# A change to a kernel

A Trainium2 kernel in raw Bass. Each change is traced through the code before it is run; then its result is given, and at the end why.

## The inputs

From the reference program:

~~~python
D_MODEL = 2048
BATCH = 1
SEQ = 256
DEPTH = 2
DEC_BATCH = 8
DEC_SEQ = 4
PAST_LEN = 2048
PAGE_SIZE = 128
N_MIXERS = 2
N_A_LAYERS = (DEPTH + 1) // 2
N_B_LAYERS = DEPTH // 2
A_HEADS = 8
A_DK = D_MODEL // (2 * A_HEADS)
A_DV = D_MODEL // A_HEADS
A_CHUNK = 64
B_EXPAND = 2
B_DINNER = B_EXPAND * D_MODEL
B_HEADDIM = 64
B_HEADS = B_DINNER // B_HEADDIM
B_GROUPS = 8
B_DSTATE = 128
B_DCONV = 4
B_CONV_DIM = B_DINNER + 2 * B_GROUPS * B_DSTATE
B_CHUNK = 128
D_FF = 5632
FFN_CONV = 3
EPS = 1e-6
kernel_name = 'hybrid_mlstm_mamba2_convffn_step'
F32 = jnp.float32
_drawn_inputs = setup_inputs
def setup_inputs(seed: int = 0) -> dict:
    key = jax.random.key(seed)
    ks = iter(jax.random.split(key, 48))
    def nrm(shape, scale):
        return scale * jax.random.normal(next(ks), shape, F32)
    a_cols = 2 * A_HEADS * A_DK + 2 * A_HEADS * A_DV + 2 * A_HEADS
    b_cols = B_DINNER + B_CONV_DIM + B_HEADS
    i_bias = nrm((N_A_LAYERS, A_HEADS), 0.1)
    f_bias = jnp.linspace(3.0, 6.0, A_HEADS, dtype=F32)[None] + nrm((N_A_LAYERS, A_HEADS), 0.1)
    dt0 = jnp.exp(jax.random.uniform(next(ks), (N_B_LAYERS, B_HEADS), F32, math.log(1e-3), math.log(1e-1)))
    b_dt_bias = dt0 + jnp.log(-jnp.expm1(-dt0))
    b_A_log = jnp.log(jax.random.uniform(next(ks), (N_B_LAYERS, B_HEADS), F32, 1.0, 16.0))
    return {
        'x_prompt': nrm((BATCH, SEQ, D_MODEL), 1.0),
        'x_sample': nrm((DEC_BATCH, DEC_SEQ, D_MODEL), 1.0),
        'state_mlstm_C': nrm((N_A_LAYERS, DEC_BATCH, A_HEADS, A_DK, A_DV), 0.3),
        'state_mlstm_n': nrm((N_A_LAYERS, DEC_BATCH, A_HEADS, A_DK), 0.3),
        'state_mlstm_m': nrm((N_A_LAYERS, DEC_BATCH, A_HEADS), 1.0),
        'state_ssm': nrm((N_B_LAYERS, DEC_BATCH, B_HEADS, B_HEADDIM, B_DSTATE), 0.5),
        'state_ssm_conv': nrm((N_B_LAYERS, DEC_BATCH, B_DCONV - 1, B_CONV_DIM), 1.0),
        'state_ffn_conv': nrm((DEPTH, DEC_BATCH, FFN_CONV - 1, 2 * D_FF), 1.0),
        'norm_mix': 1.0 + nrm((DEPTH, D_MODEL), 0.05),
        'norm_ffn': 1.0 + nrm((DEPTH, D_MODEL), 0.05),
        'norm_final': 1.0 + nrm((D_MODEL,), 0.05),
        'a_w_in': nrm((N_A_LAYERS, D_MODEL, a_cols), D_MODEL ** -0.5),
        'a_b_if': jnp.concatenate([i_bias, f_bias], axis=-1),
        'a_w_out': nrm((N_A_LAYERS, A_HEADS * A_DV, D_MODEL), (A_HEADS * A_DV) ** -0.5),
        'b_w_in': nrm((N_B_LAYERS, D_MODEL, b_cols), D_MODEL ** -0.5),
        'b_conv_w': nrm((N_B_LAYERS, B_DCONV, B_CONV_DIM), B_DCONV ** -0.5),
        'b_conv_b': nrm((N_B_LAYERS, B_CONV_DIM), 0.02),
        'b_dt_bias': b_dt_bias,
        'b_A_log': b_A_log,
        'b_D': 1.0 + nrm((N_B_LAYERS, B_HEADS), 0.1),
        'b_norm_w': 1.0 + nrm((N_B_LAYERS, B_DINNER), 0.05),
        'b_w_out': nrm((N_B_LAYERS, B_DINNER, D_MODEL), B_DINNER ** -0.5),
        'f_w_up': nrm((DEPTH, D_MODEL, 2 * D_FF), D_MODEL ** -0.5),
        'f_conv_w': nrm((DEPTH, FFN_CONV, 2 * D_FF), FFN_CONV ** -0.5),
        'f_conv_b': nrm((DEPTH, 2 * D_FF), 0.02),
        'f_w_down': nrm((DEPTH, D_FF, D_MODEL), D_FF ** -0.5),
    }
def setup_inputs(seed=0):
    import zlib
    import numpy as np
    out = dict(_drawn_inputs(seed))
    spreads = {}
    factors = {'f_conv_b': 3.875}
    for name, (base, spread) in spreads.items():
        noise = np.random.default_rng([zlib.crc32(name.encode()), seed]).standard_normal(out[name].shape)
        drawn = base * np.exp(spread * noise) if base else spread * noise
        out[name] = __import__('jax').numpy.asarray(drawn.astype(out[name].dtype))
    for name, factor in factors.items():
        out[name] = (out[name] * factor).astype(out[name].dtype)
    return out
~~~

## The kernel

This version passes the check below. Parts that the changes do not touch are left out, as marked.

~~~python
from contextlib import ExitStack
import numpy as np
import concourse.bass as bass
from concourse import mybir
F32 = mybir.dt.float32
F32R = mybir.dt.float32r
ACT = mybir.ActivationFunctionType
ALU = mybir.AluOpType
P = 128
D_MODEL = 2048
KT = D_MODEL // P
TP, NB, SL = 256, 8, 4
TS = NB * SL
T = TP + TS
A_HEADS, A_DK, A_DV = 8, 128, 256
# ... lines 16 to 18 left out
FT = D_FF // P
FH = FT // 2
# ... lines 21 to 26 stand in the diff
C_AOUT = C_AIN + 6 * A_HEADS
C_F0 = C_AOUT + KT
C_FHALF = 2 * FH + 2 * KT
C_BGATE = C_F0 + 2 * C_FHALF
C_BIN = C_BGATE + 1
C_PART = KT // 2
# ... lines 33 to 37 left out
N_FHALF = 2 * FH + KT
N_BIN = N_F0 + 2 * N_FHALF + 1
# ... lines 40 to 45 left out
ED_BIN = ED_F0 + 2 * KT
ED_F1 = ED_BIN + 4 * KT
def b_place(u, p):
    if not u.terms and u.base in (0, B_GROUPS - 1):
        return 0 if u.base == 0 else 12
    return 4 if p == 1 else 8
class Count:
    def __init__(self, base, *terms):
        self.base, self.terms = base, terms
    def plus(self, n):
        return Count(self.base + n, *self.terms)
    def times(self, n):
        return Count(self.base * n, *[(r, s * n) for r, s in self.terms])
    def add(self, reg, step):
        if isinstance(reg, int):
            return Count(self.base + reg * step, *self.terms)
        return Count(self.base, *self.terms, (reg, step))
    def half(self):
        return Count(self.base // 2, *[(r, s // 2) for r, s in self.terms])
    @property
    def value(self):
        v = self.base
        for r, s in self.terms:
            v = r * s + v
        return v
def wait(eng, sem, count):
    if isinstance(count, int):
        count = Count(count)
    if count.base <= 0:
        return
    eng.wait_ge(sem, count.value)
FIRST_DOWN = ((0, 0), (1, 0), (0, 1), (1, 1), (2, 0), (2, 1), (3, 0), (3, 1))
DOWN = ((0, 0), (0, 1), (1, 0), (1, 1), (2, 0), (2, 1), (3, 0), (3, 1))
class Own:
    def __init__(self, eng, sem):
        self.eng, self.sem, self.n = eng, sem, 0
    def mark(self, ins):
        ins.then_inc(self.sem, 1)
        self.n += 1
    def sync(self):
        wait(self.eng, self.sem, self.n)
# ... lines 87 to 89 left out
def trunk(nc, d, o):
    with ExitStack() as ctx:
        def sb(name, shape, dt=F32, stack=ctx):
            return stack.enter_context(nc.sbuf_tensor(name, shape, dt))
        def sem(name):
# ... lines 95 to 98 left out
        w_raw = sb("w_raw", [P, 2, CH])
        w_hi = sb("w_hi", [P, 2, CH], F32R)
        w_lo = sb("w_lo", [P, 2, CH], F32R)
# ... lines 102 to 145 left out
        with ExitStack() as st:
            act_hi = sb("act_hi", [P, FH, T], F32R, st)
            act_lo = sb("act_lo", [P, FH, T], F32R, st)
# ... lines 149 to 152 left out
            f_act = sb("f_act", [P, 2, T], F32, st)
# ... lines 154 to 189 left out
        b_cm = b_rows[:, 1, :].rearrange("p (b x) -> p b x", x=TS + SL)
        b_cm_of = [b_rows[:, 1, TS * b:TS * (b + 1)] for b in range(NB)]
        b_ys = b_rows[:, 2, 0:P]
        b_th = work[:, :, :].rearrange("p a t -> p (a t)")[:, 0:BP]
# ... lines 194 to 201 stand in the diff
        act_own, dve_own, pool_own, pool_passed, pe_passed = map(sem, (
            "act_own", "dve_own", "pool_own", "pool_passed", "pe_passed"))
        squared, sq_added, mean_ready, var_ready, root_ready = map(sem, (
            "squared", "sq_added", "mean_ready", "var_ready", "root_ready"))
        hn_hi_ready, hn_lo_ready, rstd_ready = map(sem, (
            "hn_hi_ready", "hn_lo_ready", "rstd_ready"))
        a_n_in, ga_exp, ga_onep, ga_ln, ga_logs, ga_rows, ga_turned, ga_done = map(sem, (
            "a_n_in", "ga_exp", "ga_onep", "ga_ln", "ga_logs", "ga_rows", "ga_turned", "ga_done"))
        a_sel_ready, a_scores, a_kv0, a_dlog, a_dexp, a_kv0_tok, a_probs, a_v1, a_v1_tok, a_vmask = map(sem, (
            "a_sel_ready", "a_scores", "a_kv0", "a_dlog", "a_dexp", "a_kv0_tok", "a_probs", "a_v1", "a_v1_tok",
            "a_vmask"))
        a_num, a_htmp, a_hhi, a_hlo, a_cupd, a_cadd, a_cp_ready = map(sem, (
            "a_num", "a_htmp", "a_hhi", "a_hlo", "a_cupd", "a_cadd", "a_cp_ready"))
        a_c_in, a_c_out = [sem("a_c_in0"), sem("a_c_in1")], [sem("a_c_out0"), sem("a_c_out1")]
        picks_ready = sem("picks_ready")
        a_cp_out, a_nm_out, a_steps, a_otanh, a_klow, a_yraw, a_ysr, ga_high, ga_low = map(sem, (
            "a_cp_out", "a_nm_out", "a_steps", "a_otanh", "a_klow", "a_yraw", "a_ysr", "ga_high", "ga_low"))
        f_old_in, f_prefix, f_tap0, f_tap1, f_conved, f_gated, f_silu, f_prod, f_ahi, f_alo, f_kept, f_new_out = map(sem, (
            "f_old_in", "f_prefix", "f_tap0", "f_tap1", "f_conved", "f_gated", "f_silu", "f_prod", "f_ahi", "f_alo",
            "f_kept", "f_new_out"))
        gb_exp, gb_onep, gb_ln, gb_logs, gb_rows, gb_turned, gb_done, gb_high, gb_low = map(sem, (
            "gb_exp", "gb_onep", "gb_ln", "gb_logs", "gb_rows", "gb_turned", "gb_done", "gb_high", "gb_low"))
        b_old_in, b_prefix, b_tap0, b_taps, b_conved, b_tanh, b_silu, b_kept, b_new_out, b_ztanh, b_zready = map(sem, (
            "b_old_in", "b_prefix", "b_tap0", "b_taps", "b_conved", "b_tanh", "b_silu", "b_kept", "b_new_out",
            "b_ztanh", "b_zready"))
        b_cbx, b_cbx_out, b_xt_out, b_xs, b_xs_out, b_bmask, b_selr, b_rowsr, b_dlog, b_dexp, b_wts, b_xwr = map(sem, (
            "b_cbx", "b_cbx_out", "b_xt_out", "b_xs", "b_xs_out", "b_bmask", "b_selr", "b_rowsr", "b_dlog", "b_dexp",
            "b_wts", "b_xwr"))
        gb_faded, gb_spread, b_cmr, b_yraw, b_ysr, b_gsum = map(sem, (
            "gb_faded", "gb_spread", "b_cmr", "b_yraw", "b_ysr", "b_gsum"))
        b_yst, b_decayed, b_sadd, b_spr, b_yg, b_gsq, b_gms, b_gvar, b_groot, b_gn, b_ghi, b_glo = map(sem, (
            "b_yst", "b_decayed", "b_sadd", "b_spr", "b_yg", "b_gsq", "b_gms", "b_gvar", "b_groot", "b_gn", "b_ghi",
            "b_glo"))
        b_s_in, b_sT_in, b_s_out, b_sp_out, b_steps, b_xhigh, b_xlow, b_blow = map(sem, (
            "b_s_in", "b_sT_in", "b_s_out", "b_sp_out", "b_steps", "b_xhigh", "b_xlow", "b_blow"))
        def packed(ap):
            return ap[:, TP:T].rearrange("p (b l) -> p b l", l=SL)
        def f_samples(ap):
            return ap[:, TP + 2:FP].rearrange("p (b l) -> p b l", l=SL + 2)
# ... lines 241 to 247 left out
        N_CONSTS = 16 * len(CONSTS)
        block = ctx.enter_context(nc.Block())
# ... lines 250 to 256 stand in the diff
            for n in range(4):
                sp.dma_start(x[:, 4 * n:4 * n + 4, :], d["x"][:, 4 * n:4 * n + 4, :]).then_inc(x_in[n], 16)
            load(Count(1), d["wa_in"][0], CH)
            for tile, name in CONSTS:
                sp.dma_start(tile[:], d[name]).then_inc(consts_in, 16)
            sp.dma_start(a_n[:], d["a_n"]).then_inc(a_n_in, 16)
# ... lines 263 to 296 left out
            b_in(Count(7), Count(C_BIN + 86))
            b_out(Count(2), Count(C_BIN + 96))
            b_out(Count(3), Count(C_BIN + 104))
            ffn(C_F1, d["wf_up1"], d["wf_down1"])
# ... lines 301 to 309 stand in the diff
                    end = last and k == len(tiles) - 1
# ... lines 311 to 316 stand in the diff
                return nc.tensor.matmul(out, lhs, rhs, start=start, stop=stop, skip_group_check=True)
            def project(c, taken, bank):
                wait(pe, proj_taken, taken)
                gemm(c, bank, hn_hi, hn_lo, range(KT))
            def norm(k):
                wait(pe, sq_added, KT * (k + 1))
                mm(ps[:, M0, 0:T], mean_mat[:], sumsq[:]).then_inc(mean_ready, 1)
# ... lines 324 to 336 left out
            def a_mix(u, p, j):
                q, k, v0, v1 = (a_io[:, p, n, :] for n in range(4))
                if j == 0:
                    wait(pe, a_sel_ready, u.plus(1))
                    wait(pe, proj_taken, u.times(6).plus(1 + 4))
# ... lines 342 to 410 left out
            def out_chunk(c, n0, m, added, hi, lo, tiles, ready=None, ready_at=None):
                for e in range(2):
                    wait(pe, res_added, added.plus(e - 3))
                    gemm(c, (n0 + 2 * m + e) % 4, hi, lo, tiles, at=8 * e, done=e == 1,
                         each=(lambda k: wait(pe, ready, ready_at[k])) if ready is not None and e == 0 else None)
# ... lines 416 to 425 left out
            out_part(Count(C_AOUT + C_PART), N_AOUT, Count(KT), a_out_hi, a_out_lo, range(8, KT), a_hlo, range(9, KT + 1))
            def ffn(layer, c0, n0, ea0, ed0, k):
                def up_four(h, i, first=False):
                    for j in range(4):
# ... lines 430 to 435 stand in the diff
                            gemm(c, bank, hn_hi, hn_lo, range(KT))
                def down_four(h, i, order):
                    for n, (j, q) in enumerate(order):
                        if q == 0:
                            wait(pe, res_added, Count(ed0 + j - 3).add(h, KT).add(i, 4))
                        elif order is FIRST_DOWN and j == 0:
                            wait(pe, f_alo, Count(layer * FT + FH).add(h, FH))
                        gemm(Count(c0 + 2 * FH + n).add(h, C_FHALF).add(i, 8), (n0 + 2 * FH + j) % 4,
                             act_hi, act_lo, range(q * FH // 2, (q + 1) * FH // 2), q == 0, q == 1)
                def half(h, done):
                    with pe.Fori(0, FH // 2 - done) as i:
                        up_four(h, i if done == 0 else i + done)
                    wait(pe, f_alo, Count(layer * FT + FH // 2).add(h, FH))
# ... lines 449 to 530 left out
            def b_group(u, p, c, mixed):
                for j in range(10):
                    wait(pe, proj_taken, u.times(10).plus(EA_BIN + j - 3))
                    gemm(c.plus(j), (N_BIN + 10 * p + j) % 4, hn_hi, hn_lo, range(KT))
                    if mixed is not None:
# ... lines 536 to 538 left out
                        b_mix(mixed, 1 - p, j)
                    elif j == 9:
                        gate_columns_b()
            b_out = b_out_hi, b_out_lo
# ... lines 543 to 552 stand in the diff
                if j < C_PART:
                    out_chunk(Count(C_BIN + 96 + j), N_BIN, j, Count(ED_BIN + 2 * KT + 2 * j), *b_out, range(4, 12),
# ... lines 555 to 559 left out
            norm(4)
        @block.scalar
# ... lines 562 to 571 stand in the diff
            def input_high(k, t):
                A(hn_hi[:, t, :], x[:, t, :], ACT.Copy, scale=norm_w[:, k, t:t + 1] if isinstance(t, int)
                  else norm_w[:, k, bass.ds(t, 1)]).then_inc(hn_hi_ready, 1)
            def new_tile(buf, t, added, sq, k):
                wait(act, res_added, added)
                wait(act, sq_added, sq.plus(-1))
                A(work[:, buf, :], x[:, t.value, :], ACT.Square).then_inc(squared, 1)
# ... lines 579 to 614 stand in the diff
                    act.wait_ge(proj_taken, 1)
                    A(a_rows[0:8, 0, :], a_rows[0:8, 0, :], ACT.Identity, bias=a_small[:, 0:1])
# ... lines 617 to 622 left out
                if j == 4:
# ... lines 624 to 629 left out
                    A(a_two[0:8, 0, T:T + TS], a_rows[0:8, 8, TP:T], ACT.Copy).then_inc(ga_high, 1)
            def gate_columns():
                act.wait_ge(ga_turned, 1)
                cols = ps[:, M1, 0:48].rearrange("p (n b h) -> p n h b", n=2, b=3)
                A(a_acol[:, :, 0:2], cols[:, 0, :, 0:2], ACT.Copy)
                A(a_wcol[:, :, 0:2], cols[:, 1, :, 0:2], ACT.Copy)
                A(a_acol[0:TS, :, 2], cols[0:TS, 0, :, 2], ACT.Copy)
                A(a_wcol[0:TS, :, 2], cols[0:TS, 1, :, 2], ACT.Copy).then_inc(ga_done, 1)
                act.wait_ge(ga_done, 1)
            def a_post(u, p, j):
                if j >= 4:
                    wait(act, proj_taken, u.times(6).plus(1 + j + 1))
                    A(a_io[:, p, j, :], a_io[:, p, j, :], ACT.Tanh, scale=0.5).then_inc(a_otanh, 1)
            def a_mix(u, p, j):
                h = u.value
                if j == 1:
# ... lines 646 to 656 left out
                    A(a_vt[0:TS, 2, 0:P], ps[0:TS, M3, 2 * P:3 * P], ACT.Copy).then_inc(a_kv0_tok, 1)
# ... lines 658 to 667 left out
                if j == 3:
                    for e in range(2):
                        wait(act, a_htmp, u.times(2).plus(e + 1))
                        A(a_out_hi[:, u.times(2).plus(e).value, :], a_h[:, e, :], ACT.Copy).then_inc(a_hhi, 1)
                if j == 4:
                    wait(act, a_cupd, u.times(4).plus(1))
                    wait(act, a_cp_out, u.times(16))
                    A(a_nnew[:, h, 0:1], ps[:, M3, A_DV:A_DV + 1], ACT.Copy)
                    A(a_cp[:], ps[:, M3, 0:A_DV], ACT.Copy).then_inc(a_cp_ready, 1)
            def a_head(u, p, mixed):
# ... lines 678 to 691 stand in the diff
                    a_head(Count(2 + n, (i, 2)), n, Count(1 + n, (i, 2)))
# ... lines 693 to 699 stand in the diff
                def half(h):
                    last = layer == 1 and h == 1
                    def pair(i, par, first_pair=False):
                        m = Count(first // 2 + par).add(h, FH).add(i, 2)
                        for j in range(2):
# ... lines 705 to 711 stand in the diff
                                wait(act, f_conved, m.times(2).plus(1 + 4 * (layer + 1)))
                                wait(act, f_alo, m.plus(-1))
                                gate, th = f_u[:, 2 * par, :], f_act[:, par, :]
                                A(th[:, 0:TP], gate[:, 0:TP], ACT.Tanh)
                                A(packed(th), f_samples(gate)[:, :, 0:SL], ACT.Tanh).then_inc(f_gated, 1)
                            wait(act, proj_taken, n.plus(ea0 + 1))
# ... lines 718 to 725 stand in the diff
                    with act.Fori(0, FH // 2 - (h == 0)) as i:
                        for par in range(2):
                            pair(i + 1 if h == 0 else i, par)
                    down(Count(c0 + 2 * FH).add(h, C_FHALF), Count(ed0).add(h, KT),
                         Count(KT * (k + 1)) if h == 1 else None, last, 2 if layer == 0 and h == 1 else None)
# ... lines 731 to 738 stand in the diff
                    own.link(A(b_rows[0:64, 1, :], b_rows[0:64, 1, :], ACT.Identity, bias=b_small[:, 0:1]))
                    A(b_amp[:], b_small[:, 1:2], ACT.Exp)
# ... lines 741 to 745 left out
                if j == 8:
                    act.wait_ge(gb_logs, 1)
                    A(b_nac2[0:64, :], b_rows[0:64, 0, :], ACT.Copy).then_inc(gb_high, 1)
# ... lines 749 to 766 left out
            def b_first_tap(u, p, j):
                wait(act, proj_taken, u.times(10).plus(EA_BIN + j + 1))
# ... lines 769 to 785 left out
            def b_mix(u, p, j):
                if j == 1:
# ... lines 788 to 796 left out
                    A(b_bt[0:TS, 2, :], ps[0:TS, M1, 2 * P:3 * P], ACT.Copy).then_inc(b_cbx_out, 1)
                if j in (2, 4, 6, 8):
# ... lines 799 to 811 left out
                    A(b_x3[TS:2 * TS, :], b_xw[0:TS, 2, :], ACT.Copy).then_inc(b_xhigh, 1)
                if j in (3, 5, 7, 9):
# ... lines 814 to 817 left out
                    A(b_sp[:], ps[:, M3, 0:P], ACT.Copy).then_inc(b_spr, 1)
                    wait(act, b_yg, n.plus(1))
                    A(b_io[:, p, 2 + k, :], b_io[:, p, 6 + k, :], ACT.Square).then_inc(b_gsq, 1)
            def b_group_norm(u, p):
                wait(act, b_gvar, u.plus(1))
                A(b_r[:], b_r[:], ACT.Sqrt).then_inc(b_groot, 1)
                for k in range(4):
                    wait(act, b_gn, u.times(4).plus(k + 1))
# ... lines 826 to 842 stand in the diff
                for n in range(2):
                    b_group(Count(2 + n, (i, 2)), n, Count(C_BIN + 20 + 10 * n, (i, C_BTURN)), Count(1 + n, (i, 2)))
                out_part(Count(C_BIN + 40, (i, C_BTURN)))
            b_group(Count(6), 0, Count(C_BIN + 76), Count(5))
# ... lines 847 to 856 stand in the diff
        @block.vector
        def _(dve):
# ... lines 859 to 868 stand in the diff
                if between is not None:
                    between()
                wait(dve, root_ready, k + 1)
                V.reciprocal(rstd[:], rstd[:]).then_inc(rstd_ready, 1)
                wait(dve, rstd_ready, k + 1)
            def input_low(k, t):
# ... lines 875 to 877 left out
                STT(hn_lo[:, t, :], x[:, t, :], w, hn_hi[:, t, :].bitcast(F32), ALU.mult, ALU.subtract).then_inc(hn_lo_ready, 1)
            def down(c0, n0, last=False, k=None):
                def four(i, tail, order=DOWN):
                    for n, (j, q) in enumerate(order):
                        ahead = tail and j == 3
                        if q == 1:
                            wait(dve, chunk_done, c0.plus(n + 1).add(i, 8))
# ... lines 885 to 917 stand in the diff
            TS_(gate_taps, gate_taps, 0.5, None, ALU.mult)
# ... lines 919 to 921 left out
            TT(fold[:], fold[:], ident[:, 3 * TS:P], ALU.add)
# ... lines 923 to 929 stand in the diff
                if j == 0:
# ... lines 931 to 943 left out
                if j == 5:
# ... lines 945 to 948 left out
                    TT(a_two[32:40, 0, T:T + TS], row(8)[:, TP:T], high[:, 0, T:T + TS], ALU.subtract).then_inc(ga_low, 1)
                if j == 2:
# ... lines 951 to 960 left out
                    V.tensor_copy(a_mnew[:, 1:], packed(row(7))[:, :, SL - 1]).then_inc(ga_logs, 1)
# ... lines 962 to 965 left out
            def a_mix(u, p, j):
                h = u.value
                q = a_io[:, p, 0, TP:T]
                if j == 1:
# ... lines 970 to 972 left out
                    STT(a_dec[0:TS, TP + P:SC], ps[0:TS, M1, TP:T], a_acol[0:TS, h, 2:3], future[0:TS, TP + P:SC],
                        ALU.subtract, ALU.max).then_inc(a_dlog, 1)
# ... lines 975 to 982 left out
                if j == 2:
                    wait(dve, a_v1_tok, u.plus(1))
                    TT(a_k3[2 * TS:3 * TS, :], a_kw[0:TS, 2, :], a_k3[0:TS, :].bitcast(F32), ALU.subtract)
                    TT(a_v3[TS:2 * TS, :], a_vt[0:TS, 2, :], a_v3[0:TS, :].bitcast(F32), ALU.subtract).then_inc(a_klow, 1)
                    wait(dve, a_otanh, u.times(2).plus(2))
                    a_link(u, 3, TS_(a_io[:, p, 4:6, :], a_io[:, p, 4:6, :], 0.5, 0.5, ALU.mult, ALU.add))
                if j == 3:
# ... lines 990 to 997 left out
                    for e in range(2):
                        n = u.times(2).plus(e)
                        wait(dve, a_hhi, n.plus(1))
                        TT(a_out_lo[:, n.value, :], a_h[:, e, :], a_out_hi[:, n.value, :].bitcast(F32),
                           ALU.subtract).then_inc(a_hlo, 1)
# ... lines 1003 to 1022 left out
            def a_take(u, p, j):
# ... lines 1024 to 1026 left out
                wait(dve, chunk_done, c.plus(1))
                STT(a_io[:, p, j, :], ps[:, c.base % 4, 0:T], A_DK ** -0.5 if j == 1 else 1.0, rstd[:], ALU.mult,
                    ALU.mult).then_inc(proj_taken, 1)
            def a_head(u, p, mixed):
                for j in range(6):
# ... lines 1032 to 1038 stand in the diff
                    a_take(u, p, j)
# ... lines 1040 to 1052 stand in the diff
                    a_head(Count(2 + n, (i, 2)), n, Count(1 + n, (i, 2)))
            for j in range(C_PART):
# ... lines 1055 to 1058 left out
            def ffn(layer, c0, n0, ea0, k):
                first = 2 * FT * layer
# ... lines 1061 to 1069 left out
                for s in range(4):
                    V.memset(f_pad[:, s, 0:2], 0.0).then_inc(f_conved, 1)
                def half(h):
                    last = layer == 1 and h == 1
                    def pair(i, par, first_pair=False):
                        m = Count(first // 2 + par).add(h, FH).add(i, 2)
                        for j in range(2):
                            s = 2 * par + j
                            n = Count(s).add(h, 2 * FH).add(i, 4)
# ... lines 1079 to 1092 stand in the diff
                                STT(prod[:, 0:TP], prod[:, 0:TP], 1.0, g[:, 0:TP], ALU.add, ALU.mult)
                                STT(packed(prod), packed(prod), 1.0, f_samples(g)[:, :, 0:SL], ALU.add,
                                    ALU.mult).then_inc(f_silu, 1)
                            wait(dve, proj_taken, n.plus(ea0 + 1))
                            wait(dve, f_tap0, n.plus(first + 1))
                            w = lambda tap: f_conv[:, layer, n.value, tap:tap + 1]
                            STT(f_u[:, s, 0:FP - 2], f_pad[:, s, 1:FP - 1], w(1), f_u[:, s, 0:FP - 2], ALU.mult,
                                ALU.add).then_inc(f_tap1, 1)
# ... lines 1101 to 1113 stand in the diff
                    with dve.Fori(0, FH // 2 - (h == 0)) as i:
                        for par in range(2):
                            pair(i + 1 if h == 0 else i, par)
                    down(Count(c0 + 2 * FH).add(h, C_FHALF), n0 + 2 * FH, last, 2 if layer == 0 and h == 1 else None)
# ... lines 1118 to 1122 left out
            for s in range(2):
                V.memset(b_pad[:, s, 0:3], 0.0).then_inc(b_conved, 1)
# ... lines 1125 to 1133 stand in the diff
                    dve.wait_ge(gb_exp, 1)
                    TS_(brow(3), brow(2), 1.0, None, ALU.add).then_inc(gb_onep, 1)
# ... lines 1136 to 1146 left out
                if j == 9:
                    dve.wait_ge(gb_high, 1)
                    TT(b_nac2[64:P, :], b_rows[0:64, 0, :], b_nac2[0:64, :].bitcast(F32), ALU.subtract).then_inc(gb_low, 1)
                    dve.wait_ge(gb_faded, 1)
                    TT(b_spread.rearrange("p (h b) -> p h b", b=NB), head_ident[0:64, :].unsqueeze(2).to_broadcast([64, 64, NB]),
                       b_ea4[:, 0, SL - 1:TS:SL].unsqueeze(1).to_broadcast([64, 64, NB]), ALU.mult).then_inc(gb_spread, 1)
                if j == 7:
                    own.link(TS_(b_rows[0:64, 2, 0:TP], b_rows[0:64, 0, 0:TP], -1.0, b_rows[0:64, 0, TP - 1:TP], ALU.mult, ALU.add))
                    end = packed(brow(0))[:, :, SL - 1:SL].to_broadcast([64, NB, SL])
                    TT(packed(brow(2)), end, packed(brow(0)), ALU.subtract).then_inc(gb_logs, 1)
            def b_take(u, p, c, j):
                wait(dve, chunk_done, c.plus(j + 1))
                src = ps[:, (N_BIN + 10 * p + j) % 4, 0:T]
                if j < 6:
                    wait(dve, b_prefix, u.times(6).plus(j + 1))
                    TT(b_pad[:, j % 2, 3:3 + TP], src[:, 0:TP], rstd[:, 0:TP], ALU.mult)
                    TT(b_samples(b_pad[:, j % 2, :])[:, :, 3:], packed(src), packed(rstd), ALU.mult).then_inc(proj_taken, 1)
                else:
                    TT(b_io[:, p, j, :], src, rstd[:], ALU.mult).then_inc(proj_taken, 1)
            def b_post(u, p, j):
                n = u.times(6).plus(j)
                if j < 6:
                    wait(dve, proj_taken, u.times(10).plus(EA_BIN + j + 1))
# ... lines 1170 to 1190 left out
            def b_mix(u, p, j):
                uv = u.value
                if j == 1:
# ... lines 1194 to 1201 left out
                    TT(b_b3[TS:2 * TS, :], b_bt[0:TS, 2, :], b_b3[0:TS, :].bitcast(F32), ALU.subtract).then_inc(b_blow, 1)
# ... lines 1203 to 1218 left out
            def b_weights(u, j):
                if j in (2, 4, 6, 8):
# ... lines 1221 to 1225 left out
                    TT(b_x3[2 * TS:3 * TS, :], b_xw[0:TS, 2, :], b_x3[0:TS, :].bitcast(F32), ALU.subtract).then_inc(b_xlow, 1)
# ... lines 1227 to 1240 left out
            def b_group_norm(u, p):
# ... lines 1242 to 1245 left out
                for k in range(4):
# ... lines 1247 to 1253 left out
                    TT(b_out_lo[:, t, :], work[:, k % 2, :], b_out_hi[:, t, :].bitcast(F32),
                       ALU.subtract).then_inc(b_glo, 1)
            def b_group(u, p, c, mixed):
                for j in range(10):
                    mixes, even = mixed is not None and j < 9, j % 2 == 1
# ... lines 1259 to 1265 stand in the diff
                        b_mix(mixed, 1 - p, 1)
                    if mixes and not even:
                        b_outputs(mixed, 1 - p, j + 1)
# ... lines 1269 to 1279 stand in the diff
                for n in range(2):
                    b_group(Count(2 + n, (i, 2)), n, Count(C_BIN + 20 + 10 * n, (i, C_BTURN)), Count(1 + n, (i, 2)))
                out_part(Count(C_BIN + 40, (i, C_BTURN)), N_BIN)
            b_group(Count(6), 0, Count(C_BIN + 76), Count(5))
            b_group(Count(7), 1, Count(C_BIN + 86), Count(6))
            for j in range(10):
# ... lines 1286 to 1299 stand in the diff
            for t in range(KT):
                STT(x[:, t, :], x[:, t, :], norm_w[:, 4, t:t + 1], rstd[:], ALU.mult, ALU.mult).then_inc(y_ready, 1)
        @block.gpsimd
        def _(pool):
            G = nc.gpsimd
            own = Own(pool, pool_own)
            def until(sem, count):
                wait(pool, sem, count)
# ... lines 1308 to 1313 left out
            def residual(norms, sq0, used=None, layer=None):
# ... lines 1315 to 1317 left out
                if layer is not None:
                    mixed_out(layer)
                    pool.dma_start(f_old[:], d["f_old"][layer]).then_inc(f_old_in, 16)
# ... lines 1321 to 1341 left out
            def a_mix(u, p, j):
                if j == 0:
                    until(a_v1, u)
                    G.tensor_copy(a_sel[:], a_pick[:, bass.ds(u.value, 1)].to_broadcast([P, P])).then_inc(a_sel_ready, 1)
                if j == 1 and not (u.base == A_HEADS - 1 and not u.terms):
                    nxt = u.plus(1)
                    until(a_c_out[1 - p], nxt.half().times(16))
                    pool.dma_start(a_c[:, 1 - p, :, :], d["a_c"][nxt.value]).then_inc(a_c_in[1 - p], 16)
# ... lines 1350 to 1355 left out
                if j == 5:
                    until(a_cadd, u.plus(1).times(4))
                    pool.dma_start(o["C_s"][u.value], a_c[:, p, :, :]).then_inc(a_c_out[p], 16)
# ... lines 1359 to 1371 left out
            def ffn(layer, k):
                first = 2 * FT * layer
# ... lines 1374 to 1601 left out
~~~

## The check

Each version is built for the chip and then run in the instruction-level simulator with its race detector on. The run must end, and the outputs must be finite and agree with the reference within bounds. A version can fail by a data race, a semaphore race, a deadlock, NaN or inf, wrong values, a read of memory that it has not written, or a refusal by the build. The simulator fills memory that was never written with NaN and refuses most reads of bytes that still belong to an earlier tile.

## Change 1, to the kernel above

~~~diff
--- before.py
+++ after.py
@@ -21,6 +21,7 @@
 EPS = 1e-6
 BIG = 1e30
 CH = 16 * P
+FRONT = CH // 2
 DCH = FH // 2 * P
 SC = TP + P + TS
 C_AIN = 1
@@ -194,8 +195,8 @@
         ps = ctx.enter_context(nc.psum_tensor("ps", [P, 8, 512], F32))
         M0, M1, M2, M3 = 4, 5, 6, 7
         raw_landed = [sem("raw_landed0"), sem("raw_landed1")]
-        w_high, w_low, chunk_done, proj_taken, res_added = map(sem, (
-            "w_high", "w_low", "chunk_done", "proj_taken", "res_added"))
+        w_high, w_low, front_done, chunk_done, proj_taken, res_added = map(sem, (
+            "w_high", "w_low", "front_done", "chunk_done", "proj_taken", "res_added"))
         consts_in, norm_w_in, y_ready, y_stored = map(sem, (
             "consts_in", "norm_w_in", "y_ready", "y_stored"))
         x_in = [sem(f"x_in{n}") for n in range(4)]
@@ -250,7 +251,7 @@
         @block.sync
         def _(sp):
             def load(c, src, cols):
-                wait(sp, w_low, c.plus(-1))
+                wait(sp, w_low, c.plus(-1).times(2))
                 sp.dma_start(w_raw[:, c.base % 2, 0:cols], src).then_inc(raw_landed[c.base % 2], 16)
             sp.dma_start(norm_w[:], d["norm_w"]).then_inc(norm_w_in, 16)
             load(Count(0), d["wa_gate"][0], CH)
@@ -301,9 +302,12 @@
         @block.tensor
         def _(pe):
             def gemm(c, bank, hi, lo, tiles, first=True, last=True, each=None, at=0, done=True):
-                wait(pe, w_low, c.plus(1))
+                if at == 0:
+                    wait(pe, w_low, c.times(2).plus(1))
                 s, out = c.base % 2, ps[:, bank, 0:T]
                 for k, t in enumerate(tiles):
+                    if at + k == FRONT // P:
+                        wait(pe, w_low, c.times(2).plus(2))
                     if each is not None:
                         each(k)
                     col = slice((at + k) * P, (at + k + 1) * P)
@@ -311,6 +315,8 @@
                     nc.tensor.matmul(out, w_hi[:, s, col], hi[:, t, :], start=first and k == 0, stop=False)
                     nc.tensor.matmul(out, w_hi[:, s, col], lo[:, t, :], start=False, stop=False)
                     m = nc.tensor.matmul(out, w_lo[:, s, col], hi[:, t, :], start=False, stop=end)
+                    if at + k == FRONT // P - 1:
+                        m.then_inc(front_done, 1)
                 if done:
                     m.then_inc(chunk_done, 1)
             def mm(out, lhs, rhs, start=True, stop=True):
@@ -430,6 +436,7 @@
                         wait(pe, proj_taken, Count(ea0 + j - 3).add(h, 2 * FH).add(i, 4))
                         c, bank = Count(c0 + j).add(h, C_FHALF).add(i, 4), (n0 + j) % 4
                         if first and j == 0:
+                            wait(pe, res_added, ed0 - 3)
                             first_project(c, bank, k)
                             norm(k)
                         else:
@@ -543,10 +550,12 @@
             b_group(Count(0), 0, Count(C_BIN), None)
             b_group(Count(1), 1, Count(C_BIN + 10), Count(0))
             with pe.Fori(0, 2) as i:
+                wait(pe, res_added, Count(ED_BIN - 3, (i, KT)))
                 for n in range(2):
                     b_group(Count(2 + n, (i, 2)), n, Count(C_BIN + 20 + 10 * n, (i, C_BTURN)), Count(1 + n, (i, 2)))
                 out_part(Count(C_BIN + 40, (i, C_BTURN)), N_BIN, Count(ED_BIN, (i, KT)), *b_out, range(4, 12), b_glo,
                          [Count(4 + k + 1, (i, 8)) for k in range(8)])
+            wait(pe, res_added, ED_BIN + 2 * KT - 3)
             b_group(Count(6), 0, Count(C_BIN + 76), Count(5))
             b_group(Count(7), 1, Count(C_BIN + 86), Count(6))
             for j in range(10):
@@ -562,10 +571,13 @@
         def _(act):
             own = Own(act, act_own)
             A = nc.scalar.activation
-            def split(c, cols=CH):
+            def front(c):
                 wait(act, raw_landed[c.base % 2], c.half().plus(1).times(16))
+                wait(act, front_done, c.plus(-1))
+                A(w_hi[:, c.base % 2, 0:FRONT], w_raw[:, c.base % 2, 0:FRONT], ACT.Copy).then_inc(w_high, 1)
+            def back(c, cols=CH):
                 wait(act, chunk_done, c.plus(-1))
-                A(w_hi[:, c.base % 2, 0:cols], w_raw[:, c.base % 2, 0:cols], ACT.Copy).then_inc(w_high, 1)
+                A(w_hi[:, c.base % 2, FRONT:cols], w_raw[:, c.base % 2, FRONT:cols], ACT.Copy).then_inc(w_high, 1)
             def norm(k):
                 wait(act, var_ready, k + 1)
                 A(rstd[:], rstd[:], ACT.Sqrt).then_inc(root_ready, 1)
@@ -579,36 +591,47 @@
                 if k is not None:
                     input_high(k, t.value)
             def down(c0, tiles_done, sq0, last=False, k=None):
-                def pair(i, tail):
+                def pair(i, tail, first=False):
                     for j in range(2):
                         for q in range(2):
                             ahead = tail and j == 1
+                            early = first and j == 0
                             if not (ahead and last):
-                                split(c0.plus(j * 2 + q + 2).add(i, 4), CH if ahead else DCH)
-                        if sq0 is not None:
-                            new_tile(j, Count(j).add(i, 2), tiles_done.plus(j + 1).add(i, 2), sq0.plus(j).add(i, 2), k)
-                with act.Fori(0, KT // 2 - 1) as i:
-                    pair(i, False)
+                                back(c0.plus(j * 2 + q + 2).add(i, 4), CH if ahead else DCH)
+                            if early:
+                                front(c0.plus(j * 2 + q + 3).add(i, 4))
+                            if q == 1 and sq0 is not None:
+                                new_tile(j, Count(j).add(i, 2), tiles_done.plus(j + 1).add(i, 2), sq0.plus(j).add(i, 2), k)
+                            if not (early or last and tail and 2 * j + q > 0):
+                                front(c0.plus(j * 2 + q + 3).add(i, 4))
+                pair(0, False, True)
+                with act.Fori(0, KT // 2 - 2) as i:
+                    pair(i + 1, False)
                 pair(KT // 2 - 1, True)
             def out_part(c, added=None, sq=None, k=None):
                 with act.Fori(0, C_PART // 2) as i:
                     for m in range(2):
-                        split(c.plus(m + 2).add(i, 2))
+                        back(c.plus(m + 2).add(i, 2))
                         for e in range(2):
                             if k is not None:
                                 t = Count(2 * m + e, (i, 4))
                                 new_tile(e, t, t.plus(added + 1), t.plus(sq), k)
-            split(Count(0))
+                        front(c.plus(m + 3).add(i, 2))
+            front(Count(0))
+            back(Count(0))
             act.wait_ge(norm_w_in, 16)
             for t in range(KT):
                 act.wait_ge(x_in[t // 4], 16)
                 input_high(0, t)
-            split(Count(1))
+            front(Count(1))
+            back(Count(1))
             for t in range(KT):
                 wait(act, sq_added, t - 1)
                 A(work[:, t % 2, :], x[:, t, :], ACT.Square).then_inc(squared, 1)
                 if t == KT // 2:
-                    split(Count(2))
+                    front(Count(2))
+                    back(Count(2))
+            front(Count(3))
             act.wait_ge(consts_in, N_CONSTS)
             def gates(j):
                 if j == 0:
@@ -678,14 +701,16 @@
                 for j in range(6):
                     if mixed is not None:
                         a_mix(mixed, 1 - p, j)
-                    split(u.times(6).plus(C_AIN + j + 2))
+                    back(u.times(6).plus(C_AIN + j + 2))
                     if mixed is None:
                         if j == 0:
                             norm(0)
                         gates(j)
                     a_post(u, p, j)
+                    if mixed is None and j == 5:
+                        gate_columns()
+                    front(u.times(6).plus(C_AIN + j + 3))
             a_head(Count(0), 0, None)
-            gate_columns()
             a_head(Count(1), 1, Count(0))
             with act.Fori(0, 3) as i:
                 for n in range(2):
@@ -693,7 +718,8 @@
             for j in range(C_PART):
                 if j < 6:
                     a_mix(Count(7), 1, j)
-                split(Count(C_AOUT + j + 2))
+                back(Count(C_AOUT + j + 2))
+                front(Count(C_AOUT + j + 3))
             out_part(Count(C_AOUT + C_PART), KT, KT, 1)
             def ffn(layer, c0, ea0, ed0, k):
                 first = 2 * FT * layer
@@ -705,7 +731,7 @@
                             s = 2 * par + j
                             n = Count(s).add(h, 2 * FH).add(i, 4)
                             c = Count(c0 + s).add(h, C_FHALF).add(i, 4)
-                            split(c.plus(2))
+                            back(c.plus(2))
                             if first_pair and j == 0:
                                 norm(k)
                             if j == 1:
@@ -718,8 +744,10 @@
                             w = lambda tap: f_conv[:, layer, n.value, tap:tap + 1]
                             A(f_u[:, s, 0:FP - 2], f_pad[:, s, 0:FP - 2], ACT.Identity, bias=w(3),
                               scale=w(0)).then_inc(f_tap0, 1)
-                        wait(act, f_prod, m.plus(1))
-                        A(act_hi[:, Count(par).add(i, 2).value, :], f_act[:, par, :], ACT.Copy).then_inc(f_ahi, 1)
+                            if j == 1:
+                                wait(act, f_prod, m.plus(1))
+                                A(act_hi[:, Count(par).add(i, 2).value, :], f_act[:, par, :], ACT.Copy).then_inc(f_ahi, 1)
+                            front(c.plus(3))
                     if h == 0:
                         pair(0, 0, True)
                         pair(0, 1)
@@ -731,8 +759,9 @@
                 half(0)
                 half(1)
             ffn(0, C_F0, EA_F0, ED_F0, 1)
-            split(Count(C_BGATE + 2))
+            back(Count(C_BGATE + 2))
             norm(2)
+            front(Count(C_BGATE + 3))
             def gates_b(j):
                 if j == 5:
                     wait(act, proj_taken, EA_BGATE + 1)
@@ -826,17 +855,20 @@
                     A(b_out_hi[:, b_place(u, p) + k, :], work[:, k % 2, :], ACT.Copy).then_inc(b_ghi, 1)
             def b_group(u, p, c, mixed):
                 for j in range(10):
-                    split(c.plus(j + 2))
+                    back(c.plus(j + 2))
                     b_first_tap(u, p, j)
                     if mixed is not None and j < 9:
                         b_mix(mixed, 1 - p, j + 1)
                     b_tanh_of(u, j)
                     if mixed is None:
                         gates_b(j)
+                    if j < 9:
+                        front(c.plus(j + 3))
                 if mixed is None:
                     gate_columns_b()
                 else:
                     b_group_norm(mixed, 1 - p)
+                front(c.plus(9 + 3))
             b_group(Count(0), 0, Count(C_BIN), None)
             b_group(Count(1), 1, Count(C_BIN + 10), Count(0))
             with act.Fori(0, 2) as i:
@@ -847,10 +879,13 @@
             b_group(Count(7), 1, Count(C_BIN + 86), Count(6))
             for j in range(10):
                 if j < C_PART:
-                    split(Count(C_BIN + 96 + j + 2))
+                    back(Count(C_BIN + 96 + j + 2))
                 if j < 9:
                     b_mix(Count(7), 1, j + 1)
+                if j < C_PART - 1:
+                    front(Count(C_BIN + 96 + j + 3))
             b_group_norm(Count(7), 1)
+            front(Count(C_BIN + 104 + 2))
             out_part(Count(C_BIN + 104), ED_BIN + 3 * KT, 3 * KT, 3)
             ffn(1, C_F1, EA_F1, ED_F1, 3)
             norm(4)
@@ -859,10 +894,15 @@
             own = Own(dve, dve_own)
             V = nc.vector
             STT, TT, TS_ = V.scalar_tensor_tensor, V.tensor_tensor, V.tensor_scalar
-            def split(c, cols=CH):
-                wait(dve, w_high, c.plus(1))
+            def low_part(c, cols):
                 s = c.base % 2
-                TT(w_lo[:, s, 0:cols], w_raw[:, s, 0:cols], w_hi[:, s, 0:cols].bitcast(F32), ALU.subtract).then_inc(w_low, 1)
+                TT(w_lo[:, s, cols], w_raw[:, s, cols], w_hi[:, s, cols].bitcast(F32), ALU.subtract).then_inc(w_low, 1)
+            def front(c):
+                wait(dve, w_high, c.times(2).plus(1))
+                low_part(c, slice(0, FRONT))
+            def back(c, cols=CH):
+                wait(dve, w_high, c.times(2).plus(2))
+                low_part(c, slice(FRONT, cols))
             def norm(k, between=None):
                 wait(dve, mean_ready, k + 1)
                 TS_(rstd[:], ps[:, M0, 0:T], EPS, None, ALU.add).then_inc(var_ready, 1)
@@ -885,33 +925,39 @@
                             t = Count(j).add(i, 4).value
                             TT(x[:, t, :], x[:, t, :], ps[:, (n0 + j) % 4, 0:T], ALU.add).then_inc(res_added, 1)
                         if not (ahead and last):
-                            split(c0.plus(n + 2).add(i, 8), CH if ahead else DCH)
+                            back(c0.plus(n + 2).add(i, 8), CH if ahead else DCH)
                         if q == 1 and k is not None:
                             input_low(k, Count(j).add(i, 4))
+                        if not (last and tail and n >= 5):
+                            front(c0.plus(n + 3).add(i, 8))
                 four(0, False, FIRST_DOWN)
                 with dve.Fori(0, KT // 4 - 2) as i:
                     four(i + 1, False)
                 four(KT // 4 - 1, True)
-            def out_chunk(c, n0, m, t, k=None, then=None):
+            def out_chunk(c, n0, m, t, k=None, then=None, ahead=True):
                 wait(dve, chunk_done, c.plus(1))
                 for e in range(2):
                     xt = x[:, t.plus(e).value, :]
                     TT(xt, xt, ps[:, (n0 + 2 * m + e) % 4, 0:T], ALU.add).then_inc(res_added, 1)
                 if then is not None:
                     then()
-                split(c.plus(2))
+                back(c.plus(2))
                 for e in range(2):
                     if k is not None:
                         input_low(k, t.plus(e))
+                if ahead:
+                    front(c.plus(3))
             def out_part(c, n0, k=None):
                 with dve.Fori(0, C_PART // 2) as i:
                     for m in range(2):
                         out_chunk(c.plus(m).add(i, 2), n0, m, Count(2 * m, (i, 4)), k)
-            split(Count(0))
+            front(Count(0))
+            back(Count(0))
             dve.wait_ge(norm_w_in, 16)
             for t in range(KT):
                 input_low(0, Count(t))
-            split(Count(1))
+            front(Count(1))
+            back(Count(1))
             dve.wait_ge(consts_in, N_CONSTS)
             TS_(b_conv[:], b_conv[:], 0.5, None, ALU.mult)
             gate_taps = f_conv[:].rearrange("p l (t two) k -> p l t two k", two=2)[:, :, :, 0, :]
@@ -923,7 +969,9 @@
             TT(a_pick[:], ident[:, 0:8], ident[:, TS:TS + 8], ALU.add).then_inc(picks_ready, 1)
             V.memset(a_dec[:], 0.0)
             V.memset(a_two[:].bitcast(F32), 0.0).then_inc(ga_high, 1)
-            split(Count(2))
+            front(Count(2))
+            back(Count(2))
+            front(Count(3))
             row = lambda n: a_rows[0:8, n, :]
             m0 = a_small[:, 2:2 + NB]
             def gates(j):
@@ -1032,7 +1080,7 @@
                     if mixed is not None:
                         a_mix(mixed, 1 - p, j)
                     if mixed is None and j == 0:
-                        split(Count(C_AIN + 2))
+                        back(Count(C_AIN + 2))
                         norm(0)
                         TT(a_rows[0:8, 0, :], ps[0:8, 0, 0:T], rstd[0:8, :], ALU.mult)
                         TT(a_rows[0:8, 1, :], ps[32:40, 0, 0:T], rstd[32:40, :], ALU.mult).then_inc(proj_taken, 1)
@@ -1040,13 +1088,16 @@
                     if mixed is not None and j == 2:
                         a_evict(mixed)
                     if not (mixed is None and j == 0):
-                        split(u.times(6).plus(C_AIN + j + 2))
+                        back(u.times(6).plus(C_AIN + j + 2))
                     if mixed is None:
                         gates(j)
+                    if not (mixed is None and j == 5):
+                        front(u.times(6).plus(C_AIN + j + 3))
             a_head(Count(0), 0, None)
             dve.wait_ge(ga_done, 1)
             dve.wait_ge(a_n_in, 16)
             own.link(V.memset(a_rows[:, 0, :], 0.0))
+            front(Count(C_AIN + 8))
             a_head(Count(1), 1, Count(0))
             with dve.Fori(0, 3) as i:
                 for n in range(2):
@@ -1079,14 +1130,14 @@
                             c = Count(c0 + s).add(h, C_FHALF).add(i, 4)
                             ahead = first_pair and j == 0
                             if ahead:
-                                norm(k, lambda: split(c.plus(2)))
+                                norm(k, lambda: back(c.plus(2)))
                             wait(dve, chunk_done, c.plus(1))
                             wait(dve, f_prefix, n.plus(first + 1))
                             src = ps[:, (c0 + s) % 4, 0:T]
                             TT(f_pad[:, s, 2:2 + TP], src[:, 0:TP], rstd[:, 0:TP], ALU.mult)
                             TT(f_samples(f_pad[:, s, :])[:, :, 2:], packed(src), packed(rstd), ALU.mult).then_inc(proj_taken, 1)
                             if not ahead:
-                                split(c.plus(2))
+                                back(c.plus(2))
                             g, v, prod = f_u[:, 2 * par, :], f_u[:, 2 * par + 1, :], f_act[:, par, :]
                             if j == 1:
                                 wait(dve, f_gated, m.plus(1))
@@ -1101,13 +1152,15 @@
                             wait(dve, f_tap1, n.plus(first + 1))
                             STT(f_u[:, s, 0:FP - 2], f_pad[:, s, 2:FP], w(2), f_u[:, s, 0:FP - 2], ALU.mult,
                                 ALU.add).then_inc(f_conved, 1)
-                        wait(dve, f_silu, m.plus(1))
-                        wait(dve, f_conved, m.times(2).plus(2 + 4 * (layer + 1)))
-                        TT(prod[:, 0:TP], prod[:, 0:TP], v[:, 0:TP], ALU.mult)
-                        TT(packed(prod), packed(prod), f_samples(v)[:, :, 0:SL], ALU.mult).then_inc(f_prod, 1)
-                        wait(dve, f_ahi, m.plus(1))
-                        t = Count(par).add(i, 2).value
-                        TT(act_lo[:, t, :], f_act[:, par, :], act_hi[:, t, :].bitcast(F32), ALU.subtract).then_inc(f_alo, 1)
+                            if j == 1:
+                                wait(dve, f_silu, m.plus(1))
+                                wait(dve, f_conved, m.times(2).plus(2 + 4 * (layer + 1)))
+                                TT(prod[:, 0:TP], prod[:, 0:TP], v[:, 0:TP], ALU.mult)
+                                TT(packed(prod), packed(prod), f_samples(v)[:, :, 0:SL], ALU.mult).then_inc(f_prod, 1)
+                                wait(dve, f_ahi, m.plus(1))
+                                t = Count(par).add(i, 2).value
+                                TT(act_lo[:, t, :], f_act[:, par, :], act_hi[:, t, :].bitcast(F32), ALU.subtract).then_inc(f_alo, 1)
+                            front(c.plus(3))
                     if h == 0:
                         pair(0, 0, True)
                         pair(0, 1)
@@ -1125,9 +1178,10 @@
             V.memset(b_cb[:], 0.0)
             V.memset(b_dec[:], 0.0)
             V.memset(b_xdt[:, 2, :], 0.0)
-            split(Count(C_BGATE + 2))
+            back(Count(C_BGATE + 2))
             norm(2)
             TT(b_rows[0:64, 1, :], ps[0:64, (N_BIN - 1) % 4, 0:T], rstd[0:64, :], ALU.mult).then_inc(proj_taken, 1)
+            front(Count(C_BGATE + 3))
             brow = lambda n: b_rows[0:64, n, :] if n < 3 else b_tmp[:, n - 3, :]
             def gates_b(j):
                 if j == 5:
@@ -1259,7 +1313,7 @@
                     b_take(u, p, c, j)
                     if mixes and even:
                         b_mix(mixed, 1 - p, j + 1)
-                    split(c.plus(j + 2))
+                    back(c.plus(j + 2))
                     if mixes and even:
                         b_weights(mixed, j + 1)
                     if mixes and j == 0:
@@ -1269,11 +1323,14 @@
                     b_post(u, p, j)
                     if mixed is None:
                         gates_b(j)
+                    if j < 9:
+                        front(c.plus(j + 3))
                 if mixed is None:
                     dve.wait_ge(gb_done, 1)
                     own.link(V.memset(b_rows[:, 1, :], 0.0))
                 else:
                     b_group_norm(mixed, 1 - p)
+                front(c.plus(9 + 3))
             b_group(Count(0), 0, Count(C_BIN), None)
             b_group(Count(1), 1, Count(C_BIN + 10), Count(0))
             with dve.Fori(0, 2) as i:
@@ -1286,14 +1343,17 @@
                 if j % 2 == 1 and j < 9:
                     b_mix(Count(7), 1, j + 1)
                 if j < C_PART:
-                    out_chunk(Count(C_BIN + 96 + j), N_BIN, j, Count(2 * j))
+                    out_chunk(Count(C_BIN + 96 + j), N_BIN, j, Count(2 * j), ahead=False)
                 if j % 2 == 1 and j < 9:
                     b_weights(Count(7), j + 1)
                 if j == 0:
                     b_mix(Count(7), 1, 1)
                 if j % 2 == 0:
                     b_outputs(Count(7), 1, j + 1)
+                if j < C_PART - 1:
+                    front(Count(C_BIN + 96 + j + 3))
             b_group_norm(Count(7), 1)
+            front(Count(C_BIN + 104 + 2))
             out_part(Count(C_BIN + 104), N_BIN, 3)
             ffn(1, C_F1, N_F1, EA_F1, 3)
             norm(4)
~~~

### Trace

1. The hunks, in the diff's order.
 - `FRONT = CH // 2` is 1024 columns (8 tiles). A new semaphore `front_done` appears.
 - SP `load` waits `w_low` at twice the old count.
 - PE `gemm` waits `w_low` at 2c+1, then 2c+2 at tile 8. It increments `front_done` at tile 7.
 - PE gains `res_added` waits before the first up chunk, at each B turn, and before group 6.
 - ACT and DVE `split` becomes `front`/`back`, on `w_raw`, `w_hi`, `w_lo`, `w_high`, `w_low`.
 - The calls are respread in `down`, `out_part`, `out_chunk`, the start, `a_head`, ACT's A out loop, `ffn`, the B gate, `b_group` and the B tail.
 - ACT `gate_columns` moves inside `a_head`. The ffn product block moves under `if j == 1`.

2. Counting on `w_high` and `w_low`. Front c must be increment 2c+1 and back c increment 2c+2, so each engine has to alternate front, back, front. Is the chain unbroken?
 - Start: f0 b0 f1 b1 f2 b2 f3. `a_head` u=0: b3 f4 ... b8. ACT gives f9 after `gate_columns`; DVE gives `front(Count(C_AIN + 8))`, also 9, after the memset.
 - Out parts: back c+2, front c+3.
 - Down tail: n=7 gives back c0+33, front c0+34, where c0+32 is `C_BGATE`. The B gate then does back `C_BGATE+2`, front `C_BGATE+3`, and group 0 opens with back `C_BIN+2`, the same chunk.
 - `b_group`: j=8 front c+11, j=9 back c+11, then front c+12.
 - B tail: j=6 front 96+9=105, j=7 back 105, `front(Count(C_BIN + 104 + 2))` is 106, and `out_part` opens with back 106.
 - Last down: DVE skips fronts for n>=5, so the last front is 24+4+3=31 and the last back 24+5+2=31. ACT's tail i=7: front 28+0+3=31, back 28+1+2=31.
 The two engines agree everywhere.

3. ACT's loop in `down`: `pair(0, False, True)`, `Fori(0, 6)` with i+1, then pair 7. That covers 0 to 7, tiles 0 to 15. With integer i, `Count.add` folds into the base and `input_high` accepts an int.

4. `w_raw` reuse. `wait(sp, w_low, c.plus(-1).times(2))` for c=2 is 2, which is back 0. For general c it is 2(c-2)+2. Both halves of chunk c-2 are consumed before the DMA overwrites the slot.

5. `w_hi` and `w_lo` reuse. Front c waits `front_done` >= c-1, so chunk c-2 has passed tile 7. Does each chunk increment exactly once?
 - Projection: tile 7 of 16.
 - Down: FH=22, so 11 tiles; k=7 hits once.
 - Out: e=0 hits at k=7, while e=1 runs tiles 8 to 15.
 `first_project` is left out and unchanged; nothing printed shows it bypassing `gemm`. The increment sits on the last of tile 7's matmuls, and the Trainium skill states that matmuls complete in program order and an engine-attached increment fires on completion. Back waits `chunk_done` >= c-1 as before. DVE writes `w_lo` only after `w_high`, so it inherits both waits.

6. Down widths. DCH is 11*128=1408, so back covers 1024:1408, a positive range. The ahead chunks use CH, on the same chunk numbers as before.

7. PSUM bank reuse. PE may now start chunk c when DVE has only reached front c, issued at the end of step c-3. Can it overwrite an unread bank?
 - Out part to ffn: each out chunk holds two banks. The first up chunk needs tile ed0-4 evicted, which count ed0-3 proves. Up chunk 1 needs tile ed0-3: front c0+1 comes after out chunk c0-2's adds. Up chunk 2: front c0+2 comes after out chunk c0-1's adds.
 - B turns: at i=1 the wait is ED_BIN+13, so tile 12 is added; the next banks follow as in ffn. Group 6 waits ED_BIN+32-3.
 - Projection to out part: out chunk c, e=0 uses the bank of c-4 and e=1 that of c-3. Front c follows the take of c-3. Chunk c+1, e=1 uses the bank of c-1, but first meets `w_low` 2(c+1)+2, which follows that take.
 - Down to the next half: front of c0+32 is issued at n=5, after tiles 0, 1 and 2 are added; up chunk 3 comes later still.
 The new waits fill the gaps that the weaker wait opens.

8. Activation operands. Down chunk 0 waits `f_alo`, and chunk (0,1) waits the full count. Second-half out chunks wait `b_glo` or `a_hlo` per tile. Rewriting `act_hi` in half 1 still follows back(c+2), which waits for up chunk 0 and thus the whole down.

9. Deadlock. Front c+3, issued in step c, needs PE through the front of chunk c+1. Does PE need later ACT or DVE work first?
 - Start: f2 needs chunk 0's front, whose `hn` writes precede it. f3 needs chunk 1's front; the square loop precedes f3, so PE `norm(0)` is fed.
 - FIRST_DOWN: ACT would block at `new_tile` 0, which needs tile 0 added after chunk n=2. Before that it issues back c0+2, front c0+3, back c0+3 and early front c0+4, so DVE's front c0+4, which comes before its add of tile 0, has its `w_high`. Closed by `if early:`.
 - Down tail: front c0+34 needs the gate chunk's front, hence `hn_lo`. ACT's tile 15 and DVE's `input_low` precede that front.
 - ffn j=1: front c0+46 needs down chunk 0, hence `f_alo`. The moved block puts `f_alo` ahead of `front(c.plus(3))`.
 - B: PE runs `gemm` j and then `b_mix` j; ACT and DVE issue mix j+1 before front c+j+3. At j=9 `b_group_norm` precedes front c+12, so out chunk 0 finds its `b_glo`.
 - B turn: DVE's front 50 in out chunk 47 waits on chunk 48, which needs ED_BIN+13, met at chunk 46.
 - A, u=0 j=5: ACT runs `gate_columns` before front 9, and DVE waits `ga_done` before its front 9. PE's turn of the gates is thus served before chunk 7.

10. A heads with mixing. ACT's `a_mix` j now comes after front of the previous step, so after chunk j's front on PE. A cycle would need PE `a_mix` j ahead of chunk j, or waiting on mix j+1. Those PE lines are left out; no printed line shows it.

11. Operands. The new slices are contiguous SBUF ranges on the engines and dtypes used before. One more semaphore is added, and no buffer grows.

12. Weighing. The riskiest new access is PE's early start on a bank still holding residual tiles, closed by `wait(pe, res_added, ed0 - 3)` and its B counterparts together with the position of each front. The remaining doubt is the hidden A mixing order, which could only give a hang. The forecast is a pass.

Verdict before the run: it passes the check (chance of passing: 83 in 100).

### Result

The version passed the check. It also gave the right result on a Trainium2 chip.

## Why change 1 passed

A near version deadlocked:

~~~text
DeadlockException: Deadlock detected!
simulate(): machine quiescent with 16 timeline(s) still parked — deadlock:
  Core 0: PE waits for DVE, DVE waits for ACT, ACT waits for PE.
  The program has branches, so an instruction said to be still to come may never run.
  Core 0: PE is stuck at I-9812 (Matmult, kernel.py:323): b_yg (Sem222) is 31 and must be >= 32. DVE I-19899 (TensorTensor, kernel.py:1288) would add 1, but comes 3 instructions after I-19894, where DVE is stuck.
  Core 0: DVE is stuck at I-19894 (TensorTensor, kernel.py:898): w_high (Sem102) is 648 and must be >= 649. ACT I-14697 (Activation, kernel.py:577) would add 1, but ACT is stuck at it; 71 more instructions would add to it.
[cut]
~~~

From that version to this one:

~~~diff
--- before.py
+++ after.py
@@ -883,7 +883,8 @@
                 if j < 9:
                     b_mix(Count(7), 1, j + 1)
-                if j < C_PART:
+                if j < C_PART - 1:
                     front(Count(C_BIN + 96 + j + 3))
             b_group_norm(Count(7), 1)
+            front(Count(C_BIN + 104 + 2))
             out_part(Count(C_BIN + 104), ED_BIN + 3 * KT, 3 * KT, 3)
             ffn(1, C_F1, EA_F1, ED_F1, 3)
@@ -1350,7 +1351,8 @@
                 if j % 2 == 0:
                     b_outputs(Count(7), 1, j + 1)
-                if j < C_PART:
+                if j < C_PART - 1:
                     front(Count(C_BIN + 96 + j + 3))
             b_group_norm(Count(7), 1)
+            front(Count(C_BIN + 104 + 2))
             out_part(Count(C_BIN + 104), N_BIN, 3)
             ffn(1, C_F1, N_F1, EA_F1, 3)
~~~

The place where the near version broke is the end of the ten-step B tail, just before the last B out part. `wait(act, front_done, c.plus(-1))` makes `front` of chunk `C_BIN + 106` wait for tile 7 of chunk `C_BIN + 104`. On PE that chunk comes after the ten-step loop that also runs group 7's remaining mixing; those PE lines are left out, so this order is inferred from the loops of ACT and DVE and from the message. So this front must not precede work the mixing needs.

The near version's guard, `if j < C_PART:`, issued it at j = 7. The printed constants give `C_BIN` = 218, so it is chunk 324, and 2·324 + 1 = 649: the `w_high` value DVE I-19894 lacks at 648. ACT I-14697 is that front's copy. The message says ACT waits for PE, and of the two waits before that copy only `front_done` >= 323 is raised by PE; it is met only by chunk 322 = `C_BIN + 104`. PE I-9812 needs `b_yg` 32, group 7's fourth (8·4), whose DVE add comes 3 instructions after the blocked one. The cycle is closed.

This version stops at `if j < C_PART - 1:` and issues `front(Count(C_BIN + 104 + 2))` after `b_group_norm(Count(7), 1)` on both engines. The DVE add then comes first. At j = 6 the last front inside the loop needs only chunk `C_BIN + 103`, PE's own j = 7 step. The rule comes from the code's waits and the message; the chip result was also right.

The trace in hindsight. The forecast rested on steps 2, 7 and 9. Step 2 counted the tail's fronts correctly (105 at j = 6, then 106), but only for parity. Step 9 tested `b_group`, the B turn and the down tail for deadlock, and left out the B tail, where the near version hung; the order there, `b_group_norm` before front 106, was not examined. Step 10 rested on left-out PE lines of the A mixing, and step 5 on the left-out `first_project`. The pass settles both for this program: no hang there, and the `front_done` counts are met. The chip run gave the right result too.

To carry over. When a weight-preparation step is moved earlier and made to wait on the matmul engine's progress, find which chunk must finish for it and list everything that engine runs before that chunk, at each phase end as well as in the steady loop; work it needs from the waiting engines must be issued before the wait.
